# A change to a kernel

A Trainium2 kernel in Tile. Each change is traced through the code before it is run; then its result is given, and at the end why.

## The inputs

From the reference program:

~~~python
D_MODEL = 2048
BATCH = 1
SEQ = 512
DEPTH = 1
H_A = 8
DQK_A = 128
DV_A = 256
D_A = H_A * DV_A
QK_A = H_A * DQK_A
CHUNK = 64
CONV_K = 4
H_B = 16
D_NOPE = 128
D_ROPE = 64
D_HQK = D_NOPE + D_ROPE
D_VB = 128
D_B = H_B * D_VB
Q_LORA = 512
KV_LORA = 512
Q_BLOCK = 128
ROPE_THETA = 10000.0
EPS = 1e-6
NEG_INF = -1e30
SPLIT_SIZES = (QK_A, QK_A, D_A, D_A, H_A, H_A, D_A, Q_LORA, KV_LORA, D_ROPE, D_B, D_MODEL, D_MODEL)
N_IN = sum(SPLIT_SIZES)
kernel_name = "hybrid_mlstm_mla_gated_block"
_drawn_inputs = setup_inputs
def setup_inputs(seed: int = 0) -> dict:
    key = jax.random.key(seed)
    ks = jax.random.split(key, 16)
    f32 = jnp.float32
    def nrm(k, shape, scale):
        return jax.random.normal(k, shape, f32) * scale
    x = nrm(ks[0], (BATCH, SEQ, D_MODEL), 1.0)
    positions = (jax.random.randint(ks[1], (BATCH, 1), 0, 1024, dtype=jnp.int32)
                 + jnp.arange(SEQ, dtype=jnp.int32)[None, :])
    norm_g = 1.0 + nrm(ks[2], (DEPTH, D_MODEL), 0.02)
    w_in = nrm(ks[3], (DEPTH, D_MODEL, N_IN), D_MODEL ** -0.5)
    kb1, kb2 = jax.random.split(ks[4])
    gate_bias = jnp.concatenate([nrm(kb1, (DEPTH, H_A), 0.1),
                                 jnp.linspace(3.0, 6.0, H_A, dtype=f32)[None, :] + nrm(kb2, (DEPTH, H_A), 0.1)], axis=-1)
    conv_w = nrm(ks[5], (DEPTH, CONV_K, 2 * QK_A), CONV_K ** -0.5)
    mlstm_norm_g = 1.0 + nrm(ks[6], (DEPTH, D_A), 0.02)
    w_a = nrm(ks[7], (DEPTH, D_A, D_MODEL), D_A ** -0.5)
    q_lat_g = 1.0 + nrm(ks[8], (DEPTH, Q_LORA), 0.02)
    kv_lat_g = 1.0 + nrm(ks[9], (DEPTH, KV_LORA), 0.02)
    w_uq = nrm(ks[10], (DEPTH, Q_LORA, H_B * D_HQK), Q_LORA ** -0.5)
    w_ukv = nrm(ks[11], (DEPTH, KV_LORA, H_B * (D_NOPE + D_VB)), KV_LORA ** -0.5)
    q_norm_g = 1.0 + nrm(ks[12], (DEPTH, D_HQK), 0.02)
    k_norm_g = 1.0 + nrm(ks[13], (DEPTH, D_HQK), 0.02)
    w_b = nrm(ks[14], (DEPTH, D_B, D_MODEL), D_B ** -0.5)
    w_out = nrm(ks[15], (DEPTH, D_MODEL, D_MODEL), D_MODEL ** -0.5)
    return {"x": x, "positions": positions, "norm_g": norm_g, "w_in": w_in, "gate_bias": gate_bias,
            "conv_w": conv_w, "mlstm_norm_g": mlstm_norm_g, "w_a": w_a, "q_lat_g": q_lat_g,
            "kv_lat_g": kv_lat_g, "w_uq": w_uq, "w_ukv": w_ukv, "q_norm_g": q_norm_g,
            "k_norm_g": k_norm_g, "w_b": w_b, "w_out": w_out}
def setup_inputs(seed=0):
    import zlib
    import numpy as np
    out = dict(_drawn_inputs(seed))
    spreads = {}
    factors = {'norm_g': 7.557,
     'mlstm_norm_g': 8.0,
     'q_lat_g': 8.0,
     'kv_lat_g': 8.0,
     'q_norm_g': 8.0,
     'k_norm_g': 8.0}
    for name, (base, spread) in spreads.items():
        noise = np.random.default_rng([zlib.crc32(name.encode()), seed]).standard_normal(out[name].shape)
        drawn = base * np.exp(spread * noise) if base else spread * noise
        out[name] = __import__('jax').numpy.asarray(drawn.astype(out[name].dtype))
    for name, factor in factors.items():
        out[name] = (out[name] * factor).astype(out[name].dtype)
    return out
~~~

## The kernel

This version passes the check below. Parts that the changes do not touch are left out, as marked.

~~~python
import math
from contextlib import ExitStack
from itertools import chain, islice
import numpy as np
import concourse.bass as bass
import concourse.tile as tile
from concourse import mybir
from concourse._compat import with_exitstack
F32 = mybir.dt.float32
F32R = mybir.dt.float32r
BF16 = mybir.dt.bfloat16
I32 = mybir.dt.int32
AF = mybir.ActivationFunctionType
ALU = mybir.AluOpType
AX = mybir.AxisListType
P = 128
S = 512
T = S // P
D = 2048
KD = D // P
EPS = 1e-6
MASKED = -1e30
H_A, DK_A, DV_A = 8, 128, 256
H_B, DN, DR, DVB = 16, 128, 64, 128
DHQ = DN + DR
LORA = 512
KL = LORA // P
OFF_QA, OFF_KA, OFF_VA, OFF_OA, OFF_IF, OFF_ZA = 0, 1024, 2048, 4096, 6144, 6160
OFF_C, OFF_ZB, OFF_GA, OFF_GB = 8208, 9296, 11344, 13392
NB_RAW, NB_W, NB_L, NB_A, NB_B, NB_HEAD, NB_T, NB_ACC, NB_AUX = 4, 3, 2, 15, 12, 17, 6, 5, 3
NB_X, NB_RING, NB_HI, NB_LO = 5, 8, 3, 2
KEYS_AHEAD, ATTN_STEP, LAST_STEP, MLSTM_STEP, OUT_AHEAD, G_AHEAD = 8000, 8830, (6570, 3500), 3400, 6000, 6
EARLY = {"lat", "c", "gz", "vh", "vl", "rope", "rk"}
# ... lines 34 to 41 left out
):
    nc = tc.nc
    V, A, G, PE, SP = nc.vector, nc.scalar, nc.gpsimd, nc.tensor, nc.sync
    cst = ctx.enter_context(tc.tile_pool(name="cst", bufs=1))
    sp = ctx.enter_context(tc.tile_pool(name="sp", bufs=4))
    tp = ctx.enter_context(tc.tile_pool(name="tp", bufs=NB_T))
    pa = ctx.enter_context(tc.tile_pool(name="pa", bufs=NB_ACC, space=bass.MemoryType.PSUM))
    pb = ctx.enter_context(tc.tile_pool(name="pb", bufs=NB_AUX, space=bass.MemoryType.PSUM))
    dp = ctx.enter_context(tc.tile_pool(name="dp", bufs=1, space=bass.MemoryType.DRAM))
    cst.tile([P, 168], F32, tag="pad", name="pad")
    pools = {}
    def open_pool(name, side="left"):
        guard = tc.tile_pool(name=name, bufs=1, side=side, reuse_waits="tile")
        pools[name] = (guard, guard.__enter__())
        return pools[name][1]
    def close_pool(name):
        pools.pop(name)[0].__exit__(None, None, None)
    uid = [0]
    def nm(s):
        uid[0] += 1
        return f"{s}_{uid[0]}"
    def const(shape, dt, name):
        return cst.tile(shape, dt, tag=name, name=name)
    big_pool = []
    def big(shape, dt, name):
        p, n = big_pool[name in EARLY and len(big_pool) > 1]
        return p.tile(shape, dt, tag="big", name=nm(name), bufs=n)
    def tmp(n, name, dt=F32):
        return tp.tile([P, 516], dt, tag="tmp", name=nm(name))[:, :n]
    def small(shape, name, bufs=None):
        return sp.tile(shape, F32, tag=name, name=nm(name), bufs=bufs)
    def acc():
        return pa.tile([P, 512], F32, tag="acc", name=nm("acc"))
    def aux():
        return pb.tile([P, 512], F32, tag="aux", name=nm("aux"))
    def f32(ap):
        return ap.bitcast(F32)
    def split(dst_hi, dst_lo, src):
        hi = A.copy(dst_hi, src)
        lo = V.tensor_tensor(dst_lo, src, f32(dst_hi), ALU.subtract)
        return hi, lo
    def split_scaled(dst_hi, dst_lo, src, scale):
        A.activation(dst_hi, src, AF.Copy, scale=scale)
        V.scalar_tensor_tensor(dst_lo, src, scale, f32(dst_hi), ALU.mult, ALU.subtract)
    def mm3(ps, lh, ll, rh, rl, start, stop):
        PE.matmul(ps, lh, rh, start=start, stop=False)
        PE.matmul(ps, lh, rl, start=False, stop=False)
        PE.matmul(ps, ll, rh, start=False, stop=stop)
    def rsqrt(dst, a, n):
        y = small([P, n], "rs_y")
        t = small([P, n], "rs_t")
        G.tensor_tensor(y, a, mhalf[:, :n], ALU.pow)
        G.tensor_tensor(t, a, y, ALU.mult)
        G.tensor_tensor(t, t, y, ALU.mult)
        G.tensor_scalar(t, t, -0.5, 1.5, ALU.mult, ALU.add)
        G.tensor_tensor(dst, t, y, ALU.mult)
# ... lines 98 to 101 left out
    def behind_parts(stack):
        for i in marks:
            stack.enter_context(tc.issue_after(i.ins))
    def behind_weights(both=False):
        stack = ExitStack()
        for i in (low[0], high[0]) if both else low:
            stack.enter_context(tc.issue_after(i.ins))
        return stack
    def load_w(src, col, width, kn, first=0):
        per = max(1, 512 // width)
        hi = lo = None
        for i in range(kn):
            k = (i + first) % kn
            if k % per == 0:
                wp = wpool[0]
                raw = wp.tile([P, per, width], F32, tag="raw", name=nm("raw"), bufs=NB_RAW)
                loads[0] = SP.dma_start(
                    raw,
                    src[k * P:(k + per) * P, col:col + width].rearrange("(r p) c -> p r c", p=P),
                )
                hi = wp.tile([P, per, width], F32R, tag="whi", name=nm("whi"), bufs=NB_W)
                lo = wp.tile([P, per, width], F32R, tag="wlo", name=nm("wlo"), bufs=NB_L)
                with ExitStack() as held:
                    if hold[0]:
                        hold[0] -= 1
                        behind_parts(held)
                    high[0], low[0] = split(hi, lo, raw)
            yield hi[:, k % per, :], lo[:, k % per, :]
    later = []
    def run_later():
        if later:
            later.pop(0)()
    def proj_tok(weights, width, lhs, kn, evac):
        ps = [acc() for _ in range(T)]
        for k, (wh, wl) in enumerate(weights):
            lh, ll = lhs(k)
            for t in range(T):
                mm3(ps[t][:, :width], lh[:, t * P:(t + 1) * P], ll[:, t * P:(t + 1) * P], wh, wl,
                    k == 0, k == kn - 1)
            run_later()
            if k < kn - 1:
                yield T * 3 * width
        for t in range(T):
            evac(t, ps[t][:, :width])
        yield T * 3 * width
    def proj_ch(weights, nsub, rhs, kn, evac):
        ps = [acc() for _ in range(nsub)]
        for k, (wh, wl) in enumerate(weights):
# ... lines 150 to 158 left out
        yield nsub * 3 * S
    def drain(gen):
        for _ in gen:
            pass
    balance = [0]
    def weave(main, filler):
        for want in main:
            balance[0] += want
            while balance[0] > 0:
                got = next(filler, None)
                if got is None:
                    balance[0] = 0
                    return drain(main)
                balance[0] -= got
# ... lines 173 to 177 left out
    def load_x(k):
        x_in[k] = tmp(512, "xr").rearrange("p (t c) -> p t c", t=T)
        SP.dma_start(x_in[k], x[0, :, k * P:(k + 1) * P].rearrange("(t p) c -> p t c", p=P))
    load_x(0)
    ident = const([P, P], F32, "ident")
# ... lines 183 to 188 left out
    H8 = KD // 2
    hN, a11, sh, sl, whole = {}, [], [], [], {}
    def make_h(k):
        xr = x_in.pop(k)
        ps = aux()
        for t in range(T):
            PE.transpose(ps[:, t * P:(t + 1) * P], xr[:, t, :], ident)
        hi = hp.tile([P, S], F32R, tag=f"hh{k}", name=nm("hh"))
        lo = hp.tile([P, S], F32R, tag=f"hl{k}", name=nm("hl"))
        split_scaled(hi, lo, ps, ng[:, k:k + 1])
        hT[k] = (hi, lo)
        half, j = divmod(k, H8)
        if half == 0:
            whole[j] = sap.tile([P, 2, S], F32, tag=f"sh{j}", name=nm("hn"))
# ... lines 203 to 205 left out
    def get_h(k):
        if k + 2 < KD and k + 2 not in hT:
            load_x(k + 2)
        if k + 1 < KD and k + 1 not in hT:
            make_h(k + 1)
        return hT[k]
# ... lines 212 to 214 left out
    cq_d = [dp.tile([P, 2, 512], F32, tag=f"cq{i}", name=f"cq{i}") for i in range(2)]
    ckv_d = [dp.tile([P, 2, 512], F32, tag=f"ckv{i}", name=f"ckv{i}") for i in range(2)]
    misc = const([P, T, 80], F32, "misc")
    in_turn = mybir.DependencyInfo(mybir.DependencyClass.NoSync, mybir.DependencyReason.DATA)
    copies = []
# ... lines 220 to 235 left out
    def load_c(col, gates):
        wp, n = wpool[0], 352 if gates else 368
        for k in range(KD):
            raw = wp.tile([P, 384], F32, tag="raw", name=nm("raw"), bufs=NB_RAW - 1)
            loads[0] = SP.dma_start(raw[:, :n], w_in[k * P:(k + 1) * P, col:col + n])
            hi = wp.tile([P, 384], F32R, tag="whi", name=nm("whi"), bufs=NB_W)
            lo = wp.tile([P, 384], F32R, tag="wlo", name=nm("wlo"), bufs=NB_L)
            split(hi[:, :n], lo[:, :n], raw[:, :n])
            if gates:
                split(hi[:, 352:368], lo[:, 352:368], wg_raw[:, k, :])
            yield hi[:, :368], lo[:, :368]
# ... lines 247 to 257 left out
    def spread_r():
        ps = aux()
        for t in range(T):
            dg = tmp(P, "diag")
            V.tensor_scalar(dg, ident, r[:, t:t + 1], None, ALU.mult)
            PE.matmul(ps[:, t * P:(t + 1) * P], ones, dg, start=True, stop=True)
        A.copy(rB, ps)
    htop_d = [dp.tile([P, 2, S], F32, tag=f"ht{k}", name=f"ht{k}") for k in range(H8)]
    def build(j):
        f = whole[j]
        sums, spills = [], []
        def normal():
            V.tensor_tensor(f, f, rB.unsqueeze(1).broadcast_to([P, 2, S]), ALU.mult)
        def parts():
            a = sap.tile([P, 2, 256], F32R, tag=f"a11_{j}", name=nm("a11"))
            b = tmp(512, "a21", F32R).rearrange("p (a c) -> p a c", a=2)
            for dst, n in ((a, 0), (b, 256)):
                split(dst[:, 0, :], dst[:, 1, :], f[:, 0, n:n + 256])
                spills.append((htop_d[j][:, :, n:n + 256], f32(dst)))
            hi = h8p.tile([P, S], F32R, tag=f"h8h{j}", name=nm("h8h"))
            lo = h8p.tile([P, S], F32R, tag=f"h8l{j}", name=nm("h8l"))
            split(hi, lo, f[:, 1, :])
            a11.append(a)
            hN[H8 + j] = (hi, lo)
        def combine():
            a, b = tmp(512, "s12"), tmp(512, "s34")
            s1, s2, s3, s4 = a[:, 0:256], a[:, 256:512], b[:, 0:256], b[:, 256:512]
            V.tensor_tensor(s1, f[:, 0, 256:512], f[:, 1, 256:512], ALU.add)
            V.tensor_tensor(s3, f[:, 0, 0:256], f[:, 0, 256:512], ALU.subtract)
            V.tensor_tensor(s2, s1, f[:, 0, 0:256], ALU.subtract)
            V.tensor_tensor(s4, f[:, 1, 0:256], s2, ALU.subtract)
            sums.extend((a, b))
        def split_sums():
            for spill in spills:
                SP.dma_start(*spill)
            hi = sap.tile([P, 4, 256], F32R, tag=f"sh{j}", name=nm("sh"))
            lo = sap.tile([P, 4, 256], F32R, tag=f"sl{j}", name=nm("sl"))
            for n, src in enumerate(sums):
                src = src.rearrange("p (a c) -> p a c", a=2)
                split(hi[:, 2 * n:2 * n + 2, :], lo[:, 2 * n:2 * n + 2, :], src)
            sh.append(hi)
            sl.append(lo)
# ... lines 300 to 331 left out
    for _ in proj_tok(load_c(OFF_C + 368, False), 368, get_h, KD, evac_c(1)):
# ... lines 333 to 338 left out
    def latent(i, src, gain):
        c = [big([P, 2, 512], F32, "c") for _ in range(2)]
        for n in range(2):
            SP.dma_start(c[n], src[n])
        yield
        for k in range(KL):
            ps = aux()
            for t in range(T):
                PE.transpose(ps[:, t * P:(t + 1) * P], c[t // 2][:, t % 2, k * P:(k + 1) * P], ident)
            lt = big([P, 2, S], F32R, "lat")
            split_scaled(lt[:, 0, :], lt[:, 1, :], ps, gain[:, k:k + 1])
            latT[i].append((lt[:, 0, :], lt[:, 1, :]))
            yield 2000
# ... lines 352 to 354 left out
    v_d = [[dp.tile([P, T, 512], F32, tag=f"v{n}{i}", name=f"v{n}{i}") for n in "hl"] for i in range(4)]
    o_d, z_d, ga_g, gb_g = [
        [dp.tile([P, T, 512], F32, tag=f"{n}{i}", name=f"{n}{i}") for i in range(4)] for n in ("od", "zd", "gga", "ggb")]
    def tanh_out(dst):
        def done(t, src, inner):
            o = src if inner else tmp(512, "ot")
            A.activation(o, src, AF.Tanh, scale=0.5)
            A.dma_start(dst[:, t, :], o)
        return done
    def silu_out(dst):
        def done(t, src, inner):
            o = tmp(512, "ot")
            A.activation(o, src, AF.Tanh, scale=0.5)
            V.scalar_tensor_tensor(o, o, 1.0, src, ALU.add, ALU.mult)
            A.dma_start(dst[:, t, :], o)
        return done
    def silu_out_ch(dst):
        def done(t, src, inner):
            o = tmp(512, "ot")
            A.activation(o, src, AF.Tanh, scale=0.5)
            V.scalar_tensor_tensor(o, o, 1.0, src, ALU.add, ALU.mult)
            n = (t // 2) * 256
            A.dma_start(dst[t % 2][:, :, n:n + 256], o.rearrange("p (s c) -> p s c", s=2))
        return done
    def split_out(dst):
        def done(t, src, inner):
            hi, lo = tmp(512, "oh", F32R), tmp(512, "ol", F32R)
            split(hi, lo, src)
            A.dma_start(dst[0][:, t, :], f32(hi))
            A.dma_start(dst[1][:, t, :], f32(lo))
        return done
    def strassen(jobs, comb):
        count = [0]
        def load(src, row, col, ring):
            if ring:
                q = count[0] % NB_RING
                count[0] += 1
                raw = st["rra" if q < NB_RING - 1 else "rrb"].tile([P, 2, 512], F32, tag=f"rr{q}", name=nm("rr"))
            else:
                raw = st["rx"].tile([P, 2, 512], F32, tag="rx", name=nm("rx"), bufs=NB_X)
            SP.dma_start(raw, src[row:row + 256, col:col + 512].rearrange("(r p) c -> p r c", p=P))
            return raw
        half = H8 * P
        def prep(c, p, j):
            src, col = c["src"], c["col"]
            x, ring = c["x"], c["ring"]
            row = j * 256
            def minus(dst, a, b):
                V.tensor_tensor(dst, a, b, ALU.subtract)
            if p == 0:
                x[j] = load(src, row, col, False)
            elif p == 1:
                ring[0, j] = load(src, row, col + 512, True)
                minus(x[j], ring[0, j], x[j])
            elif p == 2:
                ring[1, j] = load(src, half + row, col + 512, True)
                minus(x[j], ring[1, j], x[j])
            elif p == 4:
                minus(ring[1, j], ring[1, j], ring[0, j])
            elif p == 5:
                ring[2, j] = load(src, half + row, col, True)
            elif p == 6:
                minus(x[j], x[j], ring[2, j])
        def part(c, p, j):
            w = c["ring"][1 if p in (3, 4) else 2, j] if p in (3, 4, 5) else c["x"][j]
            hi = st["wh"].tile([P, 2, 512], F32R, tag="sthi", name=nm("wh"), bufs=NB_HI)
            lo = st["wl"].tile([P, 2, 512], F32R, tag="stlo", name=nm("wl"), bufs=NB_LO)
            marks[:] = split(hi, lo, w)
            c["w"] = c.get("w", []) + [(hi, lo)]
        def mult(c, p, j):
            ps = c["ps"]
            if j == 0:
                if p == 0:
                    ps["a"] = [acc(), acc()]
                elif p == 1:
                    ps["c"] = [acc(), acc()]
                elif p in (2, 6):
                    ps["b"] = [aux(), aux()]
                elif p == 4:
                    ps["d"] = [acc(), aux()]
            out = ps["acbcdab"[p]]
            hi, lo = c["w"].pop(0)
            for n in range(2):
                k = 2 * j + n
                lh, ll = comb(p, k)
                for i in range(4 if c["ch"] else 0):
                    o, ch = out[i // 2][:, (i % 2) * 256:(i % 2 + 1) * 256], slice(i * P, (i + 1) * P)
                    first = k == 0 and p not in (3, 5) and i % 2 == 0
                    PE.matmul(o, hi[:, n, ch], lh, start=first, stop=False, skip_group_check=True)
                    PE.matmul(o, hi[:, n, ch], ll, start=False, stop=False, skip_group_check=True)
                    PE.matmul(o, lo[:, n, ch], lh, start=False, stop=k == H8 - 1, skip_group_check=True)
                for i in range(0 if c["ch"] else 2):
                    tok = slice(i * P, (i + 1) * P)
                    first = k == 0 and p not in (3, 5)
                    cont = p in (3, 5)
                    PE.matmul(out[i], lh[:, tok], hi[:, n, :], start=first, stop=False, skip_group_check=cont)
                    PE.matmul(out[i], lh[:, tok], lo[:, n, :], start=False, stop=False, skip_group_check=cont)
                    PE.matmul(out[i], ll[:, tok], hi[:, n, :], start=False, stop=k == H8 - 1, skip_group_check=cont)
        def finish(c, p):
            ps, outs = c["ps"], c["outs"]
            def keep(name, src):
                c[name] = st["s15"].tile([P, 2, 512], F32, tag=name, name=nm(name))
                later.extend(lambda i=i: A.copy(c[name][:, i, :], src[i]) for i in range(2))
            def summed(i, t, n, a, b, op):
                o = tmp(512, "co")
                V.tensor_tensor(o, a, b, op)
                outs[n](t, o, True)
            if p == 0:
                keep("s1", ps["a"])
            elif p == 1:
                keep("s5", ps["c"])
            elif p in (2, 4):
                u, src = c["s1"], ps["b" if p == 2 else "d"]
                later.extend(lambda i=i: V.tensor_tensor(u[:, i, :], src[i], u[:, i, :], ALU.add) for i in range(2))
                if p == 4:
                    later.extend(lambda i=i: summed(i, 2 + i, 1, c["s5"][:, i, :], u[:, i, :], ALU.add) for i in range(2))
            elif p == 3:
                later.extend(lambda i=i: summed(i, i, 1, ps["c"][i], c["s1"][:, i, :], ALU.add) for i in range(2))
            elif p == 5:
                later.extend(lambda i=i: outs[0](i, ps["a"][i], False) for i in range(2))
            else:
                later.extend(lambda i=i: summed(i, 2 + i, 0, c["s1"][:, i, :], ps["b"][i], ALU.subtract) for i in range(2))
        steps = []
        for src, col, outs, ch in jobs:
            c = dict(src=src, col=col, outs=outs, ch=ch, x={}, ring={}, ps={})
            steps += [(c, p, j) for p in range(7) for j in range(H8 // 2)]
        prep(*steps[0])
        prep(*steps[1])
        part(*steps[0])
        for i in copies:
            tc.add_manual_dep(i.ins, marks[0].ins.name, in_turn, reason="first weights before the copies")
        for n, s in enumerate(steps):
            if n + 2 < len(steps):
                prep(*steps[n + 2])
            if n + 1 < len(steps):
                part(*steps[n + 1])
            mult(*s)
            run_later()
            if s[2] == H8 // 2 - 1:
                finish(s[0], s[1])
            yield 12 * 512
    def comb_h(p, k):
        while len(a11 if p == 0 else sh) <= k:
            run_later()
        if p == 0:
            return a11[k][:, 0, :], a11[k][:, 1, :]
        if p in (5, 6):
            n = slice((p - 5) * 256, (p - 4) * 256)
            return tuple(x[:, n] for x in hN[H8 + k])
        n = {1: 0, 2: 1, 3: 3, 4: 2}[p]
        return sh[k][:, n, :], sl[k][:, n, :]
    STP = ("rra", "rx", "wl", "wh", "rrb", "s15")
    st = {n: open_pool(n, "right") for n in STP}
    jobs = []
    gz_d = [dp.tile([P, 2, S], F32, tag=f"gz{p}", name=f"gz{p}") for p in range(8)]
    gz_pairs = [gz_d[2 * i:2 * i + 2] for i in range(4)]
    for off, dst, kind in ((OFF_OA, o_d, tanh_out), (OFF_ZA, z_d, silu_out), (OFF_GA, ga_g, tanh_out),
                           (OFF_GB, gb_g, tanh_out), (OFF_ZB, gz_pairs, silu_out_ch), (OFF_VA, v_d, split_out)):
        for i in range(2):
            jobs.append((w_in, off + 1024 * i, [kind(dst[2 * i]), kind(dst[2 * i + 1])], off == OFF_ZB))
    pos_f = const([P, T], F32, "pos_f")
    rq = const([P, 2, T, DR], F32, "rq")
    rqa, rqb = rq[:, 0], rq[:, 1]
    ssr = const([P, T], F32, "ssr")
    krope = const([P, T, DR], F32, "krope")
    def rope_setup():
# ... lines 521 to 528 left out
        MAGIC = 12582912.0
        V.tensor_scalar(jq, angf, float(np.float32(2.0 / math.pi)), MAGIC, ALU.mult, ALU.add)
        yield
        V.tensor_scalar(jq, jq, -MAGIC, None, ALU.add)
        rest = math.pi / 2
        parts = []
        for _ in range(4):
            m, e = math.frexp(rest)
            part = math.floor(m * 64) / 64 * 2.0 ** e
            parts.append(part)
            rest -= part
        parts.append(rest)
        for part in parts:
            V.scalar_tensor_tensor(angf, jq, -part, angf, ALU.mult, ALU.add)
            yield
        V.tensor_tensor(z2, angf, angf, ALU.mult)
        yield
        SC = [2.7557319e-06, -1.9841270e-04, 8.3333333e-03, -1.6666667e-01]
        CC = [-2.7557319e-07, 2.4801587e-05, -1.3888889e-03, 4.1666667e-02, -0.5]
# ... lines 548 to 587 left out
        def rope_tables(g, tab):
            ta, tb = tab[:, 0], tab[:, 1]
            g1 = g[:, 0:32].unsqueeze(1).broadcast_to([P, T, 32])
            g2 = g[:, 32:64].unsqueeze(1).broadcast_to([P, T, 32])
            G.tensor_tensor(ta[:, :, 0:32], cos_t, g1, ALU.mult)
            G.tensor_tensor(ta[:, :, 32:64], cos_t, g2, ALU.mult)
            V.scalar_tensor_tensor(tb[:, :, 0:32], sin_t, -1.0, g2, ALU.mult, ALU.mult)
            G.tensor_tensor(tb[:, :, 32:64], sin_t, g1, ALU.mult)
            return ta, tb
# ... lines 597 to 614 left out
    def normalised(src):
        def piece(t):
            x = tmp(512, "lx")
            SP.dma_start(x, src[t // 2][:, t % 2, :])
            return x
        ss = small([P, T], "ssl")
        for t in range(T):
            x = piece(t)
            yield
            yield
            A.activation(junk, x, AF.Square, accum_out=ss[:, t:t + 1])
        G.tensor_scalar(ss, ss, 1.0 / LORA, None, ALU.mult)
        ms = small([P, T], "msl")
        G.tensor_scalar(ms, msx, EPS, None, ALU.mult)
        G.tensor_tensor(ms, ms, ss, ALU.add)
        sc = small([P, T], "scl")
        rsqrt(sc, ms, T)
        for _ in range(4):
            yield
        for t in range(T):
            x = piece(t)
            yield
            yield
            V.tensor_scalar(x, x, sc[:, t:t + 1], None, ALU.mult)
            yield
            SP.dma_start(src[t // 2][:, t % 2, :], x)
    side = chain(rope_setup(), normalised(cq_d), normalised(ckv_d))
    lats = [latent(i, src, gain) for i, (src, gain) in enumerate(((cq_d, qlg), (ckv_d, kvlg)))]
    last = 28 * len(jobs) - 9
    for n, _ in enumerate(strassen(jobs, comb_h)):
        if n == last:
            close_pool("sap")
            wpool[0] = open_pool("wp")
            big_pool.extend((None, (open_pool("bpa"), NB_A)))
            for lat in lats:
                next(lat)
        elif n >= 28:
            with ExitStack() as held:
                behind_parts(held)
                next(side, None)
    assert next(side, None) is None
    hold[0] = 3
    while later:
        run_later()
    for n in reversed(STP):
        close_pool(n)
    big_pool[0] = (open_pool("bpb"), NB_B)
    htp = open_pool("htp", "right")
    for k in range(H8):
        ht = htp.tile([P, 2, S], F32R, tag=f"ht{k}", name=nm("ht"))
        SP.dma_start(f32(ht), htop_d[k])
        hN[k] = (ht[:, 0, :], ht[:, 1, :])
    def load_h(col):
        return load_w(w_in, col, 256, KD, first=H8)
    def get_n(k):
        return hN[(k + H8) % KD]
    gb_d = [dp.tile([P, 2, S], F32, tag=f"gb{p}", name=f"gb{p}") for p in range(8)]
    ga_d = [dp.tile([P, 2, S], F32, tag=f"ga{p}", name=f"ga{p}") for p in range(8)]
    def pair_proj(p, c):
        c["gz"] = big([P, 2, S], F32, "gz")
        SP.dma_start(c["gz"], gz_d[p])
        qn = big([P, T, 2, DN], F32, "qn")
        qr = tmp(512, "qr").rearrange("p (t u f) -> p t u f", t=T, u=2)
        ss = small([P, 2, T, 2], "ss")
        def evac_q(t, ps):
            pv = ps.rearrange("p (u f) -> p u f", u=2)
            A.copy(qn[:, t], pv[:, :, 0:DN])
            V.tensor_copy(qr[:, t], pv[:, :, DN:DHQ])
            for u in range(2):
                A.activation(junk[:, :DHQ], pv[:, u, :], AF.Square, accum_out=ss[:, 0, t, u:u + 1])
# ... lines 685 to 688 left out
        def evac_kv(t, ps):
            pv = ps.rearrange("p (u w f) -> p u w f", u=2, w=2)
            V.tensor_copy(kn[:, t], pv[:, :, 0, :])
            split(vh[:, t], vl[:, t], pv[:, :, 1, :])
            for u in range(2):
                A.activation(junk[:, :DN], pv[:, u, 0, :], AF.Square, accum_out=ss[:, 1, t, u:u + 1])
# ... lines 695 to 704 left out
        def ub(tab):
            return tab.unsqueeze(2).broadcast_to([P, T, 2, tab.shape[-1]])
# ... lines 707 to 714 left out
    qk_d = [dp.tile([P, 2, S], F32, tag=f"qk{h}", name=f"qk{h}") for h in range(H_A)]
    def block_qk(n):
        p, odd = divmod(n, 2)
        def evac(s, ps):
            x = tmp(512, "xq")
            A.copy(x, ps)
            A.dma_start(qk_d[2 * p + s][:, odd, :], x)
        yield from proj_ch(load_h((OFF_KA if odd else OFF_QA) + p * 256), 2, get_n, KD, evac)
    def halves(u):
        return slice(u * 64, u * 64 + 64), slice(64 - u * 64, 128 - u * 64)
    def rope_operands(c):
        ps = {}
# ... lines 727 to 731 left out
        hi = c["krh"] = big([P, 2, S], F32R, "krh")
        lo = c["krl"] = big([P, 2, S], F32R, "krl")
# ... lines 734 to 739 left out
    def transposed(src, scale, name):
        ps = aux()
        for t in range(T):
            PE.transpose(ps[:, t * P:(t + 1) * P], src(t), ident)
        o = big([P, 2, S], F32R, name)
        if scale is None:
            split(o[:, 0, :], o[:, 1, :], ps)
        else:
            split_scaled(o[:, 0, :], o[:, 1, :], ps, scale)
        return o
# ... lines 750 to 754 left out
        ps = aux()
# ... lines 756 to 778 left out
        ps = aux()
# ... lines 780 to 790 left out
        po = aux()
# ... lines 792 to 836 left out
        A.activation(e, e, AF.Exp, scale=-1.0)
# ... lines 838 to 854 left out
        ps = aux()
# ... lines 856 to 863 left out
        ps = aux()
# ... lines 865 to 869 left out
        ps = aux()
# ... lines 871 to 882 left out
    def reload(src, pool, dst, limit):
        g = []
        def fetch():
            p, n = divmod(len(g), 2)
            g.append(pool.tile([P, 2, S], F32R, tag="g", name=nm("g"), bufs=16))
            SP.dma_start(f32(g[-1][:, 1, :]), src[p][:, n, :])
        for _ in range(G_AHEAD):
            fetch()
        yield
        for k in range(KD):
            while len(g) < min(k + 1 + G_AHEAD, limit[0]):
                fetch()
            with behind_weights(True):
                split(g[k][:, 0, :], g[k][:, 1, :], f32(g[k][:, 1, :]))
            dst.append((g[k][:, 0, :], g[k][:, 1, :]))
            yield
    def lazily(g, rest):
        def get(k):
            while k + 1 >= len(g) and len(g) < KD:
                next(rest)
            return g[k]
        return get
    u_t = []
    def out_b(d):
        def evac(t, ps):
            u = u_t[d]
            V.scalar_tensor_tensor(u[:, t, :], u[:, t, :], 1.0, ps, ALU.add, ALU.mult)
        for k, want in enumerate(proj_tok(load_w(w_b, d * 512, 512, KD), 512, get_gb, KD, evac)):
            if k == (13 if d == 0 else 8):
                u_t.append(pools["up"][1].tile([P, T, 512], F32, tag=f"u{d}", name=f"u{d}"))
                SP.dma_start(u_t[d], gb_g[d])
            yield want
    def head_conv(h, c):
        xs, parts = [], []
# ... lines 917 to 924 left out
            def taps(j0, j1):
                for j in range(j0, j1):
                    V.scalar_tensor_tensor(b, xp[:, j:j + S], cw[:, k, j:j + 1], b, ALU.mult, ALU.add)
# ... lines 928 to 958 left out
    balance[0] = 0
    def ahead(only_begun=False):
        while blocks and (begun or not only_begun):
            begun[:] = [True]
            for want in blocks[0]:
                yield want
            del blocks[0], begun[:]
# ... lines 966 to 973 left out
    gp = open_pool("gp", "right")
    gB, ready = [], [12]
    rest = reload(gb_d, gp, gB, ready)
# ... lines 977 to 986 left out
    def with_start():
        for n, want in enumerate(islice(filler, 7)):
            if n < 5:
                next(start)
            yield want
# ... lines 992 to 1035 left out
    def head_mlstm(h, c):
        qT, kT, vh, vl = (c[n] for n in ("qT", "kT", "vh", "vl"))
        pt_a = [big([P, 2, S], F32R, "sta") for _ in range(2)]
        pt_b = big([P, 2, 2, 256], F32R, "stb")
        def dst(j):
            if j < 2:
                return c["wd"][j], pt_a[0][:, j, j * P:], pt_a[1][:, j, j * P:]
            o = (j - 2) * P
            return c["wd"][j], pt_b[:, 0, j - 2, o:], pt_b[:, 1, j - 2, o:]
# ... lines 1045 to 1076 left out
    def head_scale(h, c):
        num, rs, og = (c[n] for n in ("num", "rs", "og"))
        with behind_weights():
            for t in range(T):
                V.scalar_tensor_tensor(og[:, t, :], num[:, t, 0:256], rs[:, t:t + 1], og[:, t, :], ALU.mult, ALU.mult)
    def head_out(h, c):
        for s in range(2):
            ps = aux()
            for t in range(T):
                PE.transpose(ps[:, t * P:(t + 1) * P], c["og"][:, t, s * P:(s + 1) * P], ident)
            go = tmp(512, "go")
            A.activation(go, ps, AF.Copy, scale=mgh[:, 2 * h + s:2 * h + s + 1])
            SP.dma_start(ga_d[h][:, s, :], go)
        hs[h] = None
    def heads():
        conv = begin_conv(1)
        for h in range(H_A):
# ... lines 1094 to 1096 left out
            for n, want in enumerate(head_mlstm(h, hs[h])):
# ... lines 1098 to 1108 left out
                yield want
            drain(ahead)
        for _ in range(2):
            yield OUT_AHEAD
        head_scale(H_A - 1, hs[H_A - 1])
        for _ in range(2):
            yield OUT_AHEAD
        head_out(H_A - 1, hs[H_A - 1])
    def begin_conv(h):
        if h >= H_A:
            return iter(())
        conv = head_conv(h, hs[h])
        next(conv)
        return conv
    balance[0] = 0
    masks = head_masks(0, hs[0])
    for n, load in enumerate(head_load(0, hs[0])):
        next(start, None)
        if n > 2:
            next(masks, None)
        next(filler)
    for _ in range(3):
        next(filler)
    weave(heads(), filler)
    close_pool("bph")
    g2p = open_pool("g2p")
    drain(filler)
    gA = []
    get_ga = lazily(gA, reload(ga_d, g2p, gA, [KD]))
    yT = {}
    def transpose_y(k):
        ps = aux()
        for t in range(T):
            PE.transpose(ps[:, t * P:(t + 1) * P], u_t[k // 4][:, t, (k % 4) * P:(k % 4 + 1) * P], ident)
        y = gp.tile([P, 2, S], F32R, tag="g", name=nm("y"), bufs=16)
        split(y[:, 0, :], y[:, 1, :], ps)
        yT[k] = (y[:, 0, :], y[:, 1, :])
    for d in range(4):
        th = []
        def evac_a(t, ps, th=th, u=u_t[d]):
            th = th[0]
            V.scalar_tensor_tensor(th[:, t, :], th[:, t, :], 1.0, ps, ALU.add, ALU.mult)
            V.tensor_tensor(u[:, t, :], u[:, t, :], th[:, t, :], ALU.add)
        for k, _ in enumerate(proj_tok(load_w(w_a, d * 512, 512, KD), 512, get_ga, KD, evac_a)):
            if k == 8:
                th.append(g2p.tile([P, T, 512], F32, tag="gate", name=nm("gate"), bufs=1))
                SP.dma_start(th[0], ga_g[d])
        later.extend(lambda k=k: transpose_y(k) for k in range(4 * d, 4 * d + 4))
    def get_y(k):
        while k not in yT:
            run_later()
        return yT[k]
    for c0, width in ((0, 512), (512, 512), (1024, 512), (1536, 256), (1792, 256)):
        nb = slice(c0, c0 + width)
        def evac_out(t, ps, nb=nb):
            xo = tmp(nb.stop - nb.start, "xo")
            SP.dma_start(xo, x[0, t * P:(t + 1) * P, nb])
            V.scalar_tensor_tensor(xo, ps, 0.25, xo, ALU.mult, ALU.add)
            SP.dma_start(out[0, t * P:(t + 1) * P, nb], xo)
        drain(proj_tok(load_w(w_out, c0, width, KD), width, get_y, KD, evac_out))
    for name in ("g2p", "wp", "up", "gp"):
        close_pool(name)
_INS = ["x", "positions", "norm_g", "w_in", "gate_bias", "conv_w", "mlstm_norm_g", "w_a",
        "q_lat_g", "kv_lat_g", "w_uq", "w_ukv", "q_norm_g", "k_norm_g", "w_b", "w_out"]
_STACKED = {"w_in", "w_a", "w_uq", "w_ukv", "w_b", "w_out"}
def _constants():
    theta = np.float32(-math.log(10000.0)) * np.arange(0, DR, 2, dtype=np.float32) / np.float32(DR)
    freq = np.exp(theta.astype(np.float64)).astype(np.float32)
    i = np.arange(P)
    return {
        "ident_c": np.eye(P, dtype=np.float32),
        "tri_c": (i[:, None] <= i[None, :]).astype(np.float32),
        "mask_c": np.where(i[None, :] <= i[:, None], 0.0, MASKED).astype(np.float32),
        "freq_c": freq[None, :],
    }
def kernel(**inputs):
    import concourse.bacc as _bacc
    from concourse.bass_utils import run_bass_kernel_spmd as _run
    nc = _bacc.Bacc("TRN2", target_bir_lowering=False, num_devices=1, dynamic_dma_scratch_size=1024)
    arrays, args = {}, []
    for name in _INS:
# ... lines 1190 to 1194 left out
    for name, a in arrays.items():
        args.append(nc.dram_tensor(name, a.shape, mybir.dt.from_np(a.dtype), kind="ExternalInput").ap())
    args.append(nc.dram_tensor("out_0", (1, S, D), F32, kind="ExternalOutput").ap())
# ... lines 1198 to 1202 left out
~~~

## The check

Each version is built for the chip and then run in the instruction-level simulator with its race detector on. The run must end, and the outputs must be finite and agree with the reference within bounds. A version can fail by a data race, a semaphore race, a deadlock, NaN or inf, wrong values, a read of memory that it has not written, or a refusal by the build. The simulator fills memory that was never written with NaN and refuses most reads of bytes that still belong to an earlier tile. Tile gives a tile its slot at its first write; tiles of one tag take their slots in the order in which the code first writes them, while other ready work may be reordered; a deadlock over slots is found when the kernel is built.

## Change 1, to the kernel above

~~~diff
--- before.py
+++ after.py
@@ -383,22 +383,17 @@
             A.dma_start(dst[0][:, t, :], f32(hi))
             A.dma_start(dst[1][:, t, :], f32(lo))
         return done
-    def strassen(jobs, comb):
+    def strassen(jobs, comb, place, rows, nj):
         count = [0]
         def load(src, row, col, ring):
-            if ring:
-                q = count[0] % NB_RING
-                count[0] += 1
-                raw = st["rra" if q < NB_RING - 1 else "rrb"].tile([P, 2, 512], F32, tag=f"rr{q}", name=nm("rr"))
-            else:
-                raw = st["rx"].tile([P, 2, 512], F32, tag="rx", name=nm("rx"), bufs=NB_X)
+            count[0] += ring
+            raw = place("rr" if ring else "rx", count[0])
             SP.dma_start(raw, src[row:row + 256, col:col + 512].rearrange("(r p) c -> p r c", p=P))
             return raw
-        half = H8 * P
         def prep(c, p, j):
             src, col = c["src"], c["col"]
             x, ring = c["x"], c["ring"]
-            row = j * 256
+            row, row2 = rows(j)
             def minus(dst, a, b):
                 V.tensor_tensor(dst, a, b, ALU.subtract)
             if p == 0:
@@ -407,31 +402,24 @@
                 ring[0, j] = load(src, row, col + 512, True)
                 minus(x[j], ring[0, j], x[j])
             elif p == 2:
-                ring[1, j] = load(src, half + row, col + 512, True)
+                ring[1, j] = load(src, row2, col + 512, True)
                 minus(x[j], ring[1, j], x[j])
             elif p == 4:
                 minus(ring[1, j], ring[1, j], ring[0, j])
             elif p == 5:
-                ring[2, j] = load(src, half + row, col, True)
+                ring[2, j] = load(src, row2, col, True)
             elif p == 6:
                 minus(x[j], x[j], ring[2, j])
         def part(c, p, j):
             w = c["ring"][1 if p in (3, 4) else 2, j] if p in (3, 4, 5) else c["x"][j]
-            hi = st["wh"].tile([P, 2, 512], F32R, tag="sthi", name=nm("wh"), bufs=NB_HI)
-            lo = st["wl"].tile([P, 2, 512], F32R, tag="stlo", name=nm("wl"), bufs=NB_LO)
+            hi, lo = place("wh", 0), place("wl", 0)
             marks[:] = split(hi, lo, w)
             c["w"] = c.get("w", []) + [(hi, lo)]
         def mult(c, p, j):
             ps = c["ps"]
             if j == 0:
-                if p == 0:
-                    ps["a"] = [acc(), acc()]
-                elif p == 1:
-                    ps["c"] = [acc(), acc()]
-                elif p in (2, 6):
-                    ps["b"] = [aux(), aux()]
-                elif p == 4:
-                    ps["d"] = [acc(), aux()]
+                if p in (0, 1, 2, 4, 6):
+                    ps["acbcdab"[p]] = [bank() for bank in c["banks"]["acbcdab"[p]]]
             out = ps["acbcdab"[p]]
             hi, lo = c["w"].pop(0)
             for n in range(2):
@@ -442,18 +430,18 @@
                     first = k == 0 and p not in (3, 5) and i % 2 == 0
                     PE.matmul(o, hi[:, n, ch], lh, start=first, stop=False, skip_group_check=True)
                     PE.matmul(o, hi[:, n, ch], ll, start=False, stop=False, skip_group_check=True)
-                    PE.matmul(o, lo[:, n, ch], lh, start=False, stop=k == H8 - 1, skip_group_check=True)
+                    PE.matmul(o, lo[:, n, ch], lh, start=False, stop=k == 2 * nj - 1, skip_group_check=True)
                 for i in range(0 if c["ch"] else 2):
                     tok = slice(i * P, (i + 1) * P)
                     first = k == 0 and p not in (3, 5)
                     cont = p in (3, 5)
                     PE.matmul(out[i], lh[:, tok], hi[:, n, :], start=first, stop=False, skip_group_check=cont)
                     PE.matmul(out[i], lh[:, tok], lo[:, n, :], start=False, stop=False, skip_group_check=cont)
-                    PE.matmul(out[i], ll[:, tok], hi[:, n, :], start=False, stop=k == H8 - 1, skip_group_check=cont)
+                    PE.matmul(out[i], ll[:, tok], hi[:, n, :], start=False, stop=k == 2 * nj - 1, skip_group_check=cont)
         def finish(c, p):
             ps, outs = c["ps"], c["outs"]
             def keep(name, src):
-                c[name] = st["s15"].tile([P, 2, 512], F32, tag=name, name=nm(name))
+                c[name] = place(name, 0)
                 later.extend(lambda i=i: A.copy(c[name][:, i, :], src[i]) for i in range(2))
             def summed(i, t, n, a, b, op):
                 o = tmp(512, "co")
@@ -475,9 +463,9 @@
             else:
                 later.extend(lambda i=i: summed(i, 2 + i, 0, c["s1"][:, i, :], ps["b"][i], ALU.subtract) for i in range(2))
         steps = []
-        for src, col, outs, ch in jobs:
-            c = dict(src=src, col=col, outs=outs, ch=ch, x={}, ring={}, ps={})
-            steps += [(c, p, j) for p in range(7) for j in range(H8 // 2)]
+        for src, col, outs, ch, banks in jobs:
+            c = dict(src=src, col=col, outs=outs, ch=ch, banks=banks, x={}, ring={}, ps={})
+            steps += [(c, p, j) for p in range(7) for j in range(nj)]
         prep(*steps[0])
         prep(*steps[1])
         part(*steps[0])
@@ -490,7 +478,9 @@
                 part(*steps[n + 1])
             mult(*s)
             run_later()
-            if s[2] == H8 // 2 - 1:
+            if nj < 4:
+                run_later()
+            if s[2] == nj - 1:
                 finish(s[0], s[1])
             yield 12 * 512
     def comb_h(p, k):
@@ -503,6 +493,16 @@
             return tuple(x[:, n] for x in hN[H8 + k])
         n = {1: 0, 2: 1, 3: 3, 4: 2}[p]
         return sh[k][:, n, :], sl[k][:, n, :]
+    BANKS = {"a": (acc, acc), "b": (aux, aux), "c": (acc, acc), "d": (acc, aux)}
+    def place_in(kind, n):
+        if kind == "rr":
+            q = (n - 1) % NB_RING
+            return st["rra" if q < NB_RING - 1 else "rrb"].tile([P, 2, 512], F32, tag=f"rr{q}", name=nm("rr"))
+        pool, dt, n = {"rx": ("rx", F32, NB_X), "wh": ("wh", F32R, NB_HI), "wl": ("wl", F32R, NB_LO)}.get(
+            kind, ("s15", F32, 1))
+        return st[pool].tile([P, 2, 512], dt, tag=kind, name=nm(kind), bufs=n)
+    def rows_in(j):
+        return j * 256, H8 * P + j * 256
     STP = ("rra", "rx", "wl", "wh", "rrb", "s15")
     st = {n: open_pool(n, "right") for n in STP}
     jobs = []
@@ -511,7 +511,7 @@
     for off, dst, kind in ((OFF_OA, o_d, tanh_out), (OFF_ZA, z_d, silu_out), (OFF_GA, ga_g, tanh_out),
                            (OFF_GB, gb_g, tanh_out), (OFF_ZB, gz_pairs, silu_out_ch), (OFF_VA, v_d, split_out)):
         for i in range(2):
-            jobs.append((w_in, off + 1024 * i, [kind(dst[2 * i]), kind(dst[2 * i + 1])], off == OFF_ZB))
+            jobs.append((w_in, off + 1024 * i, [kind(dst[2 * i]), kind(dst[2 * i + 1])], off == OFF_ZB, BANKS))
     pos_f = const([P, T], F32, "pos_f")
     rq = const([P, 2, T, DR], F32, "rq")
     rqa, rqb = rq[:, 0], rq[:, 1]
@@ -641,7 +641,7 @@
     side = chain(rope_setup(), normalised(cq_d), normalised(ckv_d))
     lats = [latent(i, src, gain) for i, (src, gain) in enumerate(((cq_d, qlg), (ckv_d, kvlg)))]
     last = 28 * len(jobs) - 9
-    for n, _ in enumerate(strassen(jobs, comb_h)):
+    for n, _ in enumerate(strassen(jobs, comb_h, place_in, rows_in, H8 // 2)):
         if n == last:
             close_pool("sap")
             wpool[0] = open_pool("wp")
@@ -1135,14 +1135,64 @@
     drain(filler)
     gA = []
     get_ga = lazily(gA, reload(ga_d, g2p, gA, [KD]))
-    yT = {}
+    yT, first_half = {}, {}
+    y_tiles = []
+    def turned(d, n):
+        ps = aux()
+        for t in range(T):
+            PE.transpose(ps[:, t * P:(t + 1) * P], u_t[d][:, t, n * P:(n + 1) * P], ident)
+        return ps
     def transpose_y(k):
-        ps = aux()
-        for t in range(T):
-            PE.transpose(ps[:, t * P:(t + 1) * P], u_t[k // 4][:, t, (k % 4) * P:(k % 4 + 1) * P], ident)
-        y = gp.tile([P, 2, S], F32R, tag="g", name=nm("y"), bufs=16)
+        ps = turned(*divmod(k, 4))
+        n = k - H8
+        if n < 6:
+            if n % 2 == 0:
+                y_tiles.append(pools["up"][1].tile([P, 2, 2, S], F32R, tag=f"u{n // 2}", name=nm("y")))
+            y = y_tiles[-1][:, n % 2]
+        else:
+            y = gp.tile([P, 2, S], F32R, tag="g", name=nm("y"), bufs=16)
         split(y[:, 0, :], y[:, 1, :], ps)
         yT[k] = (y[:, 0, :], y[:, 1, :])
+    def sums_y(d, n):
+        f, a, b = [], [], []
+        def copies():
+            for m in (n, n + 2):
+                ps = turned(d, m)
+                f.append(tmp(512, "yf"))
+                A.copy(f[-1], ps)
+        def combine():
+            a.append(tmp(512, "s12"))
+            b.append(tmp(512, "s34"))
+            s1, s2, s3, s4 = a[0][:, 0:256], a[0][:, 256:512], b[0][:, 0:256], b[0][:, 256:512]
+            V.tensor_tensor(s1, f[0][:, 256:512], f[1][:, 256:512], ALU.add)
+            V.tensor_tensor(s3, f[0][:, 0:256], f[0][:, 256:512], ALU.subtract)
+            V.tensor_tensor(s2, s1, f[0][:, 0:256], ALU.subtract)
+            V.tensor_tensor(s4, f[1][:, 0:256], s2, ALU.subtract)
+        def parts():
+            if n == 0:
+                first_half[d] = gp.tile([P, 2, 2, 256], F32R, tag="g", name=nm("ya"), bufs=16)
+            one = first_half[d][:, n]
+            two = gp.tile([P, 2, S], F32R, tag="g", name=nm("yb"), bufs=16)
+            split(one[:, 0, :], one[:, 1, :], f[0][:, 0:256])
+            split(two[:, 0, :], two[:, 1, :], f[1])
+            yT[4 * d + n] = [one, two]
+        def part_sums():
+            hi = gp.tile([P, 4, 256], F32R, tag="g", name=nm("yh"), bufs=16)
+            lo = gp.tile([P, 4, 256], F32R, tag="g", name=nm("yl"), bufs=16)
+            for m, src in enumerate((a[0], b[0])):
+                src = src.rearrange("p (a c) -> p a c", a=2)
+                split(hi[:, 2 * m:2 * m + 2, :], lo[:, 2 * m:2 * m + 2, :], src)
+            yT[4 * d + n] += [hi, lo]
+        return copies, combine, parts, part_sums
+    def comb_y(p, k):
+        one, two, hi, lo = yT[k // 2 * 4 + k % 2]
+        if p == 0:
+            return one[:, 0, :], one[:, 1, :]
+        if p in (5, 6):
+            n = slice((p - 5) * 256, (p - 4) * 256)
+            return two[:, 0, n], two[:, 1, n]
+        n = {1: 0, 2: 1, 3: 3, 4: 2}[p]
+        return hi[:, n, :], lo[:, n, :]
     for d in range(4):
         th = []
         def evac_a(t, ps, th=th, u=u_t[d]):
@@ -1153,19 +1203,49 @@
             if k == 8:
                 th.append(g2p.tile([P, T, 512], F32, tag="gate", name=nm("gate"), bufs=1))
                 SP.dma_start(th[0], ga_g[d])
-        later.extend(lambda k=k: transpose_y(k) for k in range(4 * d, 4 * d + 4))
-    def get_y(k):
-        while k not in yT:
+        while later:
             run_later()
-        return yT[k]
+        if d < 2:
+            for n in range(2):
+                later.extend(sums_y(d, n))
+        else:
+            later.extend(lambda k=k: transpose_y(k) for k in range(4 * d, 4 * d + 4))
+    part_d = [dp.tile([P, T, 512], F32, tag=f"part{i}", name=f"part{i}") for i in range(4)]
+    def part_out(dst):
+        def done(t, src, inner):
+            o = src
+            if not inner:
+                o = tmp(512, "ot")
+                A.copy(o, src)
+            A.dma_start(dst[:, t, :], o)
+        return done
+    keeps = []
+    def place_y(kind, n):
+        if kind in ("s1", "s5"):
+            if kind == "s1":
+                keeps.append(g2p.tile([P, T, 512], F32, tag="gate", name=nm("keep"), bufs=1))
+            return keeps[-1][:, 0:2] if kind == "s1" else keeps[-1][:, 2:4]
+        return g2p.tile([P, 2, 512], F32 if kind in ("rr", "rx") else F32R, tag="g", name=nm(kind), bufs=16)
+    banks0 = {"a": (aux, aux), "b": (acc, acc), "c": (acc, acc), "d": (acc, aux)}
+    jobs = [(w_out, 1024 * i, [part_out(part_d[2 * i]), part_out(part_d[2 * i + 1])], False, (banks0, BANKS)[i])
+            for i in range(2)]
+    drain(strassen(jobs, comb_y, place_y, lambda j: (j * 512, j * 512 + 256), 2))
+    while later:
+        run_later()
     for c0, width in ((0, 512), (512, 512), (1024, 512), (1536, 256), (1792, 256)):
         nb = slice(c0, c0 + width)
-        def evac_out(t, ps, nb=nb):
-            xo = tmp(nb.stop - nb.start, "xo")
-            SP.dma_start(xo, x[0, t * P:(t + 1) * P, nb])
-            V.scalar_tensor_tensor(xo, ps, 0.25, xo, ALU.mult, ALU.add)
-            SP.dma_start(out[0, t * P:(t + 1) * P, nb], xo)
-        drain(proj_tok(load_w(w_out, c0, width, KD), width, get_y, KD, evac_out))
+        xo = []
+        def rest(t, nb=nb, xo=xo, width=width):
+            xo.append(tmp(width, "xo"))
+            SP.dma_start(xo[t], x[0, t * P:(t + 1) * P, nb])
+            po = tmp(width, "po")
+            SP.dma_start(po, part_d[nb.start // 512][:, t, nb.start % 512:nb.start % 512 + width])
+            V.scalar_tensor_tensor(xo[t], po, 0.25, xo[t], ALU.mult, ALU.add)
+        def evac_out(t, ps, nb=nb, xo=xo):
+            V.scalar_tensor_tensor(xo[t], ps, 0.25, xo[t], ALU.mult, ALU.add)
+            SP.dma_start(out[0, t * P:(t + 1) * P, nb], xo[t])
+        later.extend([lambda: None] * 2 + [lambda t=t: rest(t) for t in range(4)])
+        drain(proj_tok(load_w(w_out[H8 * P:, :], c0, width, H8), width, lambda k: yT[H8 + k], H8, evac_out))
     for name in ("g2p", "wp", "up", "gp"):
         close_pool(name)
 _INS = ["x", "positions", "norm_g", "w_in", "gate_bias", "conv_w", "mlstm_norm_g", "w_a",
~~~

### Trace

1. The hunks in order.
 - `strassen` gains `place, rows, nj`. `load` takes its tile from `place`, and `row2` replaces `half + row`.
 - `part` takes `wh`/`wl` from `place`. `mult` takes PSUM banks from `c["banks"]`, and the stop test becomes `2 * nj - 1`.
 - `keep` uses `place`. Jobs carry `banks`, `nj` sets the step count, and a second `run_later` runs when `nj < 4`.
 - `BANKS`, `place_in` and `rows_in` restate the old arrangement for the `w_in` call.
 - The tail gets `turned`, `sums_y`, `comb_y`, `part_out`, `place_y`, `banks0`, DRAM tiles `part_d`, a second `strassen` call over `w_out` rows 0..1023, and a plain projection of rows 1024..2047.

2. Is the first call unchanged? `count[0] += ring` precedes `place`, so the first ring load has n=1 and q=0, the eighth has q=7 in `rrb`, and the ninth has q=0 again. `rows_in(j)` gives j*256 and 1024+j*256. `nj`=4 gives stop at k=7 and 28 steps per job, matching `last = 28 * len(jobs) - 9`. Tag names change but pools and bufs do not. `s15` holds s1 and s5 with one buffer each. Closed.

3. Does the algebra of the second call match? `rows(j)` = (512j, 512j+256): k tiles 4j+n and 4j+2+n. `comb_y(p, k)` with k=2j+n looks up `yT[4j+n]`, built from `turned(d, n)` and `turned(d, n + 2)`. For k=3 that is yT[5], holding tiles 5 and 7, and the weights are rows 512+128=640 and 768+128=896, which are tiles 5 and 7. s1..s4 repeat `combine`, and the map {1:0, 2:1, 3:3, 4:2} is the same. The indices agree.

4. Slots of `gp` tag "g" (16, each 4 KiB): first_half 2, `two` 4, hi/lo 8, which is 14. k=14 and k=15 (n=6, 7) make 16. `gB` is finished by `drain(filler)`. k=8..13 go to tags u0, u1, u2 at 2*2*512*4 = 8192 bytes, equal to a u tile. u0 was last read by `sums_y(0, ·)` during d=2, u1 by `sums_y(1, ·)` during d=2 as well (the former during d=1), and u2 by `transpose_y(8..11)` during d=3. Correction: `sums_y(0, ·)` runs during d=1 only. Each old tile's last read is traced before its successor's first write. No overrun here.

5. Slots of `g2p` tag "g" (16): x 2, ring up to 6, and about three weight pairs, 14 in all. Each `gA` tile frees as the d=3 projection passes it. The gate slot: `th` of d=3 ends with its evac, and the second job's `keep("s1")` is placed after step 0 of that job has run both p=6 sums through two `run_later` calls. It fits.

6. In-place hazard with `nj`=2: `prep(steps[2])` rewrites x[0] at n=0, after `part(steps[0])`. `prep(steps[3])` rewrites x[1] at n=1, after `part(steps[1])` at n=0. For p=4, `prep` rewrites ring[1, 0] at n=6, after `part(steps[6])` at n=5. Reads always precede rewrites.

7. PSUM. Job 0: a = 2 aux, c = 2 acc, b = 2 acc, d = acc + aux. `transpose_y(12..15)` uses the third aux in steps 0 and 1, before d. acc peak is 4 of 5, aux 3 of 3. Job 1 at p=4: a 2 + c 2 + d 1 = 5 acc, while b's aux pair was read out at p=3. p=4 queues four items, and two steps at two each empty them before p=5 adds more. Starts at k==0 clear only their own bank, since each output has a whole bank. No bank shortage.

8. `later` and tmp (6 slots): `sums_y` keeps at most 4. The last loop keeps 4 `xo` plus `po`, with six entries over eight k trips, so `xo[0..3]` exist before `evac_out`. `rest` reuses an outer name, but every queued lambda runs within its own iteration. `part_d` columns: 1792 gives tile 3, offset 256, written by job 1's outs[1]. Every byte has a writer.

9. What else does `strassen` read from outside that a second call meets again? These lines are retained:
 `for i in copies:`
 `tc.add_manual_dep(i.ins, marks[0].ins.name, in_turn, reason="first weights before the copies")`.
 `copies` is the outer list created as `copies = []` before `strassen`. The `def copies()` in `sums_y` is local and does not replace it. Its filling lies in left-out lines near `evac_c`. No printed line empties it, either in `strassen` or between the calls.

10. Direction of the edge: the first argument is the instruction object and the second a name. The reason says the weights come first, so each listed copy is ordered behind `marks[0]`. In the first call that is harmless: the first `w_in` weight split needs only a load and a slot.

11. In the second call `marks` is overwritten by `part(*steps[0])`, so `marks[0]` is now the `A.copy` splitting the first `w_out` tile. Its source x[0] comes from `g2p` tag "g", whose 16 slots hold `gA`, so it waits for w_a matmuls of d=3. Those need `ga_d`, every head of the mLSTM, and the projections of the normalised input. `g2p` itself opens after `close_pool("bph")`.

12. Does that chain contain the early copies? They are the copies the first call placed behind its first weights, which fits the evacuation of the c projection into `cq_d`, `ckv_d` and `misc`. The gates in that column range feed the mLSTM, and the accumulator banks those copies free are needed by every later `acc()`. The copies then wait on `marks[0]`, which waits on matmuls that wait on the copies. `NoSync` only drops a semaphore; the ordering remains, and scheduling takes place over the whole trace at the context's exit, so the early copies are not already placed. The Trainium skill's PSUM page says TensorE's only output is PSUM, so a matmul whose `acc()` tile finds no free slot has to wait. The cycle stands if the list is non-empty, as its loop in the passing code implies.

13. Weighing: data flow, slots, banks and algebra of the new tail hold. The one fault found is the replayed manual ordering, an ordering cycle present on every schedule and met when the kernel is built. The uncertainty is the left-out code that fills `copies` and might empty it. The forecast is a deadlock found by the build.

Verdict before the run: it deadlocks (chance of passing: 30 in 100).

### Result

The version deadlocked.

~~~text
DeadlockException: Deadlock detected!
Tile acc_312_1629 (needed by I-1633, InstMatmult from kernel.py::438) is waiting for a slot of tag 'acc' of pool 'pa' (bufs=5); all of that tag's slots are held by acc_216_1118, acc_217_1119, acc_218_1120, acc_219_1121, acc_311_1628.
Tile wl_319_1655 (needed by I-1657, InstTensorTensor from kernel.py::81) is waiting for a slot of tag 'wl' of pool 'wl' (bufs=2); all of that tag's slots are held by wl_307_1619, wl_310_1625.
Tile wh_323_1679 (needed by I-1681, InstTensorCopy from kernel.py::80) is waiting for a slot of tag 'wh' of pool 'wh' (bufs=3); all of that tag's slots are held by wh_306_1618, wh_309_1624, wh_318_1654.
Tile rr_374_1990 (needed by I-1991, InstDMACopy from kernel.py::391) is waiting for a slot of tag 'rr0' of pool 'rra' (bufs=1); all of that tag's slots are held by rr_322_1676.
Tile rr_377_2008 (needed by I-2009, InstDMACopy from kernel.py::391) is waiting for a slot of tag 'rr1' of pool 'rra' (bufs=1); all of that tag's slots are held by rr_327_1703.
Tile rr_380_2026 (needed by I-2027, InstDMACopy from kernel.py::391) is waiting for a slot of tag 'rr2' of pool 'rra' (bufs=1); all of that tag's slots are held by rr_331_1723.
Tile rr_383_2045 (needed by I-2046, InstDMACopy from kernel.py::391) is waiting for a slot of tag 'rr3' of pool 'rra' (bufs=1); all of that tag's slots are held by rr_336_1745.
Tile rx_403_2166 (needed by I-2167, InstDMACopy from kernel.py::391) is waiting for a slot of tag 'rx' of pool 'rx' (bufs=5); all of that tag's slots are held by rx_304_1614, rx_305_1616, rx_308_1622, rx_317_1652, rx_400_2148.
Tile rr_416_2236 (needed by I-2237, InstDMACopy from kernel.py::391) is waiting for a slot of tag 'rr4' of pool 'rra' (bufs=1); all of that tag's slots are held by rr_339_1765.
Tile rr_419_2257 (needed by I-2258, InstDMACopy from kernel.py::391) is waiting for a slot of tag 'rr5' of pool 'rra' (bufs=1); all of that tag's slots are held by rr_342_1784.
[cut]
~~~

## Trying a fix

Steps 9 to 12 found it. Matmult I-1633 waits for a slot for acc_312_1629; acc_216_1118 to acc_219_1121, likely the c projection's banks, and acc_311_1628 hold all five. Replayed `copies` edges keep the evacuations behind the second call's `marks[0]`. The list must be emptied once used.

~~~diff
--- before.py
+++ after.py
@@ -472,4 +472,5 @@
         for i in copies:
             tc.add_manual_dep(i.ins, marks[0].ins.name, in_turn, reason="first weights before the copies")
+        copies.clear()
         for n, s in enumerate(steps):
             if n + 2 < len(steps):
~~~

The first call still records its edges, and the second then finds an empty list, so no early copy waits for `w_out` weights. `clear` changes the outer list without rebinding it. The tail stays within 5 acc, 3 aux, 6 tmp and 16 slots in each `g` pool. Remaining risk: a left-out reader of `copies`, or a fault in the new tail that the deadlock hid, such as a space total or a value outside the bounds. Chance of passing: 86 in 100.

The patched version passed the check.

The run confirms that emptying `copies` removes the deadlock and that the new tail agrees with the reference within the bounds; the patched version was not run on a chip. The patch cures the fault for the check and keeps the first call's edges, giving up no part of the change. The cause's "likely the c projection's banks" and the forecast's "left-out reader" concern left-out lines. The counts in the forecast were not measured one by one.

## Why change 1 failed

A NoSync edge needs no semaphore, yet it still binds the order in which instructions are scheduled, so early work must not be ordered behind later work that depends on it. The rule follows from the build's deadlock with the replayed edges and its pass without them. Before the change `strassen` was called once, so its loop over `copies` ran once, with `marks[0]` the first `w_in` split.

On a chip. The build stops while the instructions are being ordered, so no program exists and nothing reaches a chip.

The trace in hindsight. The forecast of a deadlock found by the build was right. Steps 9 to 12 decided it: the retained loop over `copies`, the overwritten `marks`, and the chain from the tail split back to the early copies. Step 12 rested on left-out lines for what `copies` holds ("which fits the evacuation of the c projection"); the older acc tiles in the message support that reading. Its words that those banks "are needed by every later `acc()`" go too far: `acc_311_1628` took the fifth bank, and `acc_312_1629` was the one left without a slot. The added `copies.clear()` settles the doubt in step 13 whether the list might be emptied elsewhere: if it had been, the added line would have changed nothing. Step 4 first put the last read of u0 in d=2 and itself corrected this to d=1. The patched version passed with one line more, so the check found no fault in the indices, slots and banks of steps 2 to 8.

To carry over. When a helper that ran once is made callable again, check each outer list it reads or overwrites, above all lists that feed manual ordering edges. A replayed edge can tie early instructions to late ones that depend on them.
